# A change to a kernel

A Trainium2 kernel in raw Bass. Each change is traced through the code before it is run; then its result is given, and at the end why.

## The inputs

From the reference program:

~~~python
D_MODEL = 1024
BATCH = 1
SEQ = 512
DEPTH = 1
D_MIX = D_MODEL
D_GROUP = D_MIX // 4
HEAD_DIM = 64
N_HEADS = D_GROUP // HEAD_DIM
Q_BLOCK = 128
RWKV_LORA = 32
CONV_WIDTH = 4
LRU_C = 8.0
RMS_EPS = 1e-6
GN_EPS = 64e-5
N_RWKV_SHIFT = 3 * D_GROUP + 2 * RWKV_LORA
N_IN = 14 * D_GROUP + N_HEADS + 2 * RWKV_LORA
DEPTH_2 = 2
GRID_W = 64
CTX_LEN = 256
N_MIXERS = 4
GROUP_W = D_MODEL // N_MIXERS
MIX_W = N_MIXERS * GROUP_W
N_FOURIER = GROUP_W // HEAD_DIM
N_DIFF = GROUP_W // HEAD_DIM
DIFF_QK = HEAD_DIM // 2
DIFF_V = HEAD_DIM
N_NA = GROUP_W // HEAD_DIM
NA_KH_MAX = 8
NA_KW = 16
N_GMLP = GROUP_W // HEAD_DIM
CHUNK = 128
D_FF = 2816
CONV_W = 3
ROPE_BASE = 10000.0
EPS = 1e-6
IN_W = GROUP_W + 3 * GROUP_W + 3 * GROUP_W + 2 * GROUP_W
_drawn_inputs = setup_inputs
def setup_inputs(seed=0):
    out = dict(first_inputs(seed))
    for name, value in second_inputs(seed + 1).items():
        if name != "x":
            out[name + "_2"] = value
    return out
def setup_inputs(seed=0):
    import zlib
    import numpy as np
    out = dict(_drawn_inputs(seed))
    spreads = {}
    factors = {'rwkv_w2': 8.0,
     'rwkv_a0': 4.527,
     'rwkv_a2': 4.866,
     'rwkv_k_k': 4.205,
     'rwkv_k_a': 3.335,
     'rwkv_ln_g': 4.309,
     'rwkv_ln_b': 8.0,
     'lru_b_a': 8.0,
     'lru_b_x': 8.0,
     'g_mix_2': 8.0,
     'g_ffn_2': 6.663,
     'diff_qn_2': 8.0,
     'diff_kn_2': 8.0,
     'diff_lam_2': 8.0,
     'diff_subln_2': 64.0,
     'na_qn_2': 8.0,
     'na_kn_2': 8.0,
     'na_rpb_2': 64.0,
     'gmlp_norm_2': 8.0,
     'gmlp_b_2': 8.0,
     'ffn_conv_b_2': 7.089}
    for name, (base, spread) in spreads.items():
        noise = np.random.default_rng([zlib.crc32(name.encode()), seed]).standard_normal(out[name].shape)
        drawn = base * np.exp(spread * noise) if base else spread * noise
        out[name] = jnp.asarray(drawn.astype(out[name].dtype))
    for name, factor in factors.items():
        out[name] = (out[name] * factor).astype(out[name].dtype)
    return out
~~~

## The kernel

This version passes the check below. Parts that the changes do not touch are left out, as marked.

~~~python
from contextlib import ExitStack
import numpy as np
import concourse.bass as bass
from concourse import mybir
F32 = mybir.dt.float32
F32R = mybir.dt.float32r
ALU = mybir.AluOpType
ACT = mybir.ActivationFunctionType
AX = mybir.AxisListType.X
ds = bass.ds
P = 128
D = 1024
KD = D // P
S = 512
# ... lines 15 to 19 left out
H = 4
HD = 64
R = 32
# ... lines 23 to 27 left out
PAD = 4
RING = 4
CH = 128
LEVELS = 7
DECAY = float(np.exp(-0.5))
HALF = DECAY * CH / 2
FQ, FK, SQ, SK, RR, RK, RV, MISC, LX, GATE = 0, 2, 4, 6, 8, 10, 12, 14, 15, 17
N1F, N1T = 25, 4
ORDER = (LX, LX + 1, MISC, RK, RK + 1, RR, RR + 1, RV, RV + 1, GATE + 6, GATE + 7, FQ, FQ + 1,
# ... lines 37 to 66 left out
MU_COLUMN = {RR: 0, RR + 1: 1, RK: 2, RK + 1: 3, RV: 4, RV + 1: 5, MISC: 6}
# ... lines 68 to 71 left out
MOD_PAIRS = MOD_UNITS // 2
MOD_PASS = (16, 8)
MOD_ROWS = 32
CONST, CONST_FIRST = {}, {}
# ... lines 76 to 83 stand in the diff
        _table[_name] = (_at, _at + _n)
        _at += _n
PRM = {}
_at = 0
for _name, _n in (("norm_g", KD), ("final_g", KD), ("mu", 7), ("w0", 2), ("a0", 2), ("k_k", 2),
                  ("k_a", 2), ("r_k", 2), ("conv_w", 8), ("conv_b", 2), ("b_a", 2), ("b_x", 2),
                  ("lam", 2), ("b_f", 1), ("c", 2 * KD),
                  ("g_mix", 2 * KD), ("g_ffn", 2 * KD), ("b_ada", 2 * 48), ("conv_b2", 2 * 44),
                  ("conv_w2", 2 * 3 * 44), ("subln", 2), ("dqn", 2), ("dkn", 2), ("nqn", 2), ("nkn", 2),
                  ("gmlp_b", 2 * H)):
    PRM[_name] = (_at, _at + _n)
    _at += _n
NPRM = _at
# ... lines 97 to 109 left out
        self.sem = ctx.enter_context(nc.semaphore(name))
        self.n = 0
        self.base = 0
    def up(self, instruction, by=1):
        instruction.then_inc(self.sem, by)
        self.n += by
        return self.n
def start_phase(K):
    for s in K.signals.values():
        s.base = s.n
# ... lines 120 to 141 left out
    K.met.n = goal
    start_phase(K)
def arena(K, ctx, name, shape, dtype=F32):
    K.serial += 1
    return ctx.enter_context(K.nc.sbuf_tensor(f"{name}_{K.serial}", shape, dtype))
def arena_pair(K, ctx, name, shape):
    return arena(K, ctx, name + "_high", shape, F32R), arena(K, ctx, name + "_low", shape, F32R)
# ... lines 149 to 153 left out
def const(K, name, rows=slice(0, P)):
    if name in CONST:
        a, b = CONST[name]
# ... lines 157 to 162 stand in the diff
def row(K, name, first=0, n=G):
    a = ROW[name][0] + first
    return K.rows_first[:, a:a + n] if a < ROWS_FIRST else K.rows[:, a - ROWS_FIRST:a - ROWS_FIRST + n]
# ... lines 166 to 182 left out
def first_norm(K, src, dst, t, rstd, gain):
# ... lines 184 to 186 left out
    def _(act):
# ... lines 188 to 193 left out
        link(act, K.act_step, act.activation(rstd, K.ps[0][:, :], ACT.Ln, bias=K.eps[:, 0:1], scale=1.0 / D))
        rstd_ready.up(act.activation(rstd, rstd, ACT.Exp, scale=-0.5))
        for k in range(KD):
            act.wait_ge(scaled.sem, scaled.base + k + 1)
            high_ready.up(act.copy(dst[0][:, k, :], t[:, k, :]))
# ... lines 199 to 201 left out
    def _(pe):
        pe.wait_ge(K.signals["loaded"].sem, K.signals["loaded"].n)
        pe.wait_ge(added.sem, added.base + 1)
        stat.up(pe.matmul(K.ps[0][:, :], const(K, "ones"), rstd, start=True, stop=True))
# ... lines 206 to 224 left out
def finish_norm(K, src, dst, parts, t, rstd, extra=None):
# ... lines 226 to 272 left out
def split_moving(K, src, dst, w, units=range(KD)):
# ... lines 274 to 284 left out
def split_high(K, act, i, j, guard=True):
# ... lines 286 to 289 left out
    act.copy(K.w_high[:, q % 2], K.ring[:, q % RING]).then_inc(K.high_split.sem, 1)
def split_low(K, dve, i, j):
    q = K.unit + j
    dve.wait_ge(K.high_split.sem, i * RING + (K.high_split.n + j))
    dve.tensor_tensor(K.w_low[:, q % 2], K.ring[:, q % RING], K.w_high[:, q % 2].bitcast(F32),
                      ALU.subtract).then_inc(K.unit_used.sem, 1)
# ... lines 296 to 298 left out
        split_high(K, act, 0, 0, guard=False)
# ... lines 300 to 328 left out
def unit_part(K, pe, q, j, moving, s, pace=None, order=range(KD)):
    bank, a, b = ((j, 0, S), (4 + j, S, S + C))[s]
# ... lines 331 to 336 left out
def project(K, count, with_ctx, evac_main, evac_ctx, moving, waits=None, paired=False, gather=None, beside=None,
            end=True, order=range(KD)):
    main_free, ctx_free, lat_done = (K.signals[n] for n in ("main_free", "ctx_free", "lat_done"))
    square, gathered, added = (K.signals[n] for n in ("square", "gathered", "added"))
    first = K.unit
# ... lines 342 to 427 left out
def softmax_attention(K, items, neg_lam=None, beside=None, dve_beside=None, act_beside=None,
                      end=True, slots=2, follows=None):
    n_comp = len(items[0]["scores"])
    scored, max_ready, exped, weighted, turned_up, turned_out, mixed, put = (K.signals[n] for n in (
        "scored", "max_ready", "exped", "weighted", "turned_up", "turned_out", "mixed", "put"))
# ... lines 433 to 435 left out
    with ExitStack() as ctx:
# ... lines 437 to 488 left out
                tiles = items[t]["tiles"]
# ... lines 490 to 508 left out
        def _(dve):
            def maxima(t):
                kw, bias = items[t]["kw"], items[t]["bias"]
# ... lines 512 to 517 left out
            def combine(t):
                kw = items[t]["kw"]
# ... lines 520 to 543 left out
        def _(act):
            def exponentials(t):
                kw = items[t]["kw"]
                if t >= depth:
                    act.wait_ge(turned_up.sem, turned_up.base + t - depth + 1)
                for c in range(n_comp):
                    act.wait_ge(max_ready.sem, max_ready.base + t * n_comp + c + 1)
                    exped.up(act.activation(probs[:, t % depth, c, 0:kw], score_tile(t, c, 0, kw), ACT.Exp,
                                            bias=neg_max[:, t, c:c + 1], accum_out=row_sum[:, t, c:c + 1]))
            def copy_turned(t):
# ... lines 554 to 556 left out
                kw = items[t]["kw"]
                turned_out.up(act.copy(turned[:, t % 2, 0:kw], turn_tile(t, 0, kw)))
# ... lines 559 to 568 left out
def to_feature_major(K, y, tiles, put):
    turned_up, put_done = K.signals["turned_up"], K.signals["put"]
    @K.block.tensor
    def _(pe):
        for u in range(2):
            for n, m in enumerate(tiles):
                mm = pe.transpose(K.ps[u][:, n * P:n * P + P], y[:, m, u * P:u * P + P], const(K, "ident"))
            turned_up.up(mm)
    @K.block.vector
    def _(dve):
        for u in range(2):
            dve.wait_ge(turned_up.sem, turned_up.base + u + 1)
            put_done.up(put(dve, u, K.ps[u][:, 0:len(tiles) * P]))
# ... lines 582 to 588 stand in the diff
        for t in range(NT):
            kw = (t + 1) * P
# ... lines 591 to 598 stand in the diff
        modulation_pairs(K, pe, t < len(items))
        turn(pe, t)
    def dve_beside(dve, t):
        normalise(dve, t)
# ... lines 603 to 605 left out
def finish_recurrence(K, p, recurrent, small):
    y, spare, v_tok, bonus = recurrent
    stats, stats2 = small(672, NT * H), small(688, NT * H)
# ... lines 609 to 615 left out
    per_head = lambda ap: ap.unsqueeze(2).to_broadcast([P, NT * H, HD])
    per_tile = lambda ap: ap.unsqueeze(1).to_broadcast([P, NT, G])
    centred, squared, normal, y_done, y_turned, lam_ready, lam_exped = (K.signals[n] for n in (
        "centred", "y_squared", "normal", "y_done", "bank_up", "lam_ready", "lam_exped"))
    def turn(pe, t):
        if t in (10, 11):
# ... lines 622 to 624 left out
            for m in range(NT):
                mm = pe.transpose(K.ps[2 + u][:, m * P:m * P + P], y[:, m, u * P:u * P + P], const(K, "ident"))
# ... lines 627 to 632 left out
    def normalise(dve, t):
        if t == 0:
            link(dve, K.dve_step, dve.tensor_reduce(stats, yh, AX, ALU.add))
            link(dve, K.dve_step, dve.tensor_scalar(stats, stats, 1.0 / HD, None, ALU.mult))
            centred.up(dve.tensor_tensor(yh, yh, per_head(stats), ALU.subtract))
        elif t == 2:
            dve.wait_ge(squared.sem, squared.base + 1)
            centred.up(dve.tensor_reduce(stats2, sqh, AX, ALU.add))
        elif t == 4:
# ... lines 642 to 687 left out
def stick_breaking_attention(K, ctx, p, v, out, parts):
    scored, zed, softp, summed, diff, weighed, mixed, put = (K.signals[n] for n in (
        "scored", "exped", "soft", "summed", "prepared", "weighted", "mixed", "put"))
# ... lines 691 to 748 left out
    def _(act):
# ... lines 750 to 779 left out
        split_high(K, act, 0, 0, guard=False)
        act.wait_ge(put.sem, put.base + H)
# ... lines 782 to 784 left out
    def _(dve):
# ... lines 786 to 794 left out
            softp.up(dve.tensor_tensor(part, part, const(K, "strict_t"), ALU.mult))
# ... lines 796 to 806 left out
        def low(n):
            k = TILE_ORDER[n]
            dve.wait_ge(high_ready.sem, high_ready.base + n + 1)
            low_ready.up(dve.tensor_tensor(parts[1][:, k, :], p[:, GATE + k, PAD:], parts[0][:, k, :].bitcast(F32),
                                           ALU.subtract))
# ... lines 812 to 830 left out
        output(H - 1)
        low(7)
    K.unit_used.n += 1
def recur_and_project(K, pairs, p, v, h, scratch, small):
# ... lines 835 to 840 left out
    fox_gate, fox_soft, bonus_up = sig["fox_gate"], sig["fox_soft"], sig["bonus_up"]
# ... lines 842 to 847 left out
    shifted, low = K.mods_by_row[:, 0], K.mods_by_row[:, 1]
    y = nd[:, :, :].rearrange("p i s -> p (i s)").rearrange("p (c f) -> p c f", c=NT)
    lora, u = small(0, G, slice(0, 64)), small(G, G)
    state = small(2 * G, 2 * HD).rearrange("p (i d) -> p i d", i=2)
# ... lines 852 to 858 stand in the diff
    lru_w = scratch[:, 10].rearrange("p (a b) -> p a b", a=4)
    col = lambda first: p[:, first:first + 2, PAD:PAD + S]
    r, k, vv = col(RR), col(RK), col(RV)
    tok = [x[:, :, :].rearrange("p i s -> p (i s)").rearrange("p (c f) -> p c f", c=NT) for x in (t0, t1, t2, cl)]
    a_tok, b_tok, k_tok, v_tok = tok
    heads = [(e, i) for e in range(2) for i in range(2)]
    wide = lambda ap: ap.unsqueeze(1).to_broadcast([P, 2, P])
    flat = lambda ap: ap.rearrange("p e i t -> p (e i t)")
    four = lambda ap: ap.unsqueeze(1).to_broadcast([P, 4, HD])
    M_BANK, T_BANK, W_BANK = (6, 2), (0, 3), (2, 0)
    STEPS = LEVELS - 1
    rooms = [[scratch[:, n] for n in range(7)],
             [scratch[:, n] for n in range(7, 12)] + [p[:, LX + n, PAD:] for n in range(2)]]
# ... lines 872 to 875 left out
    x_mat = [p[:, RV + b, PAD:PAD + 2 * P].rearrange("p (e i t) -> p e i t", e=2, i=2) for b in range(2)]
    halves = (slice(0, HD), slice(HD, P))
    ta_t = shifted.rearrange("p (b i t) -> p b i t", b=2, i=2)
    w1 = low.rearrange("p (b f) -> p b f", b=2)
    row64 = lambda e: slice(64 * e, 64 * e + HD)
    hcol = lambda e, i: slice(i * P + e * HD, i * P + e * HD + HD)
# ... lines 882 to 890 left out
    def first_high(act, n):
# ... lines 892 to 894 left out
        act.copy(K.w_high[:, n % 2], K.ring[:, q % RING]).then_inc(K.high_split.sem, 1)
    def first_low(dve, n):
# ... lines 897 to 899 left out
        dve.tensor_tensor(K.w_low[:, n % 2], K.ring[:, q % RING], K.w_high[:, n % 2].bitcast(F32),
                          ALU.subtract).then_inc(K.unit_used.sem, 1)
# ... lines 902 to 910 left out
    def _(pe):
        filler = [N_STEADY, 0]
        K.pairs_modulated, K.mods_summed, K.mods_copied = 0, sig["mods_summed"], sig["mods_copied"]
# ... lines 914 to 949 left out
        for j in range(N_STEADY):
# ... lines 951 to 973 left out
            if j == 8:
                pe.wait_ge(kk_out.sem, kk_out.base + 3)
                for c in range(NT):
                    for i in range(2):
                        at = c * H + i * 2
# ... lines 979 to 995 left out
        def produce(c):
# ... lines 997 to 1003 left out
            if c % 2:
                pe.wait_ge(t_out[0].sem, t_out[0].base + c // 2 * LEVELS + 1)
# ... lines 1006 to 1009 left out
            for e in range(2):
                rw = row64(e)
                for n, (l, m) in enumerate(((kk, rate), (rate, kk), (k, kk), (k, r), (rate, r))):
                    for i in range(2):
                        at = (n % 2) * 2 * P + i * P
# ... lines 1015 to 1017 left out
        def level_m(g, lev, b):
# ... lines 1019 to 1021 left out
            pe.wait_ge(t_out[b].sem, t_out[b].base + g * LEVELS + lev)
# ... lines 1023 to 1084 left out
        for g in range(NT // 2):
# ... lines 1086 to 1089 left out
            pe.wait_ge(t_out[1].sem, t_out[1].base + g * LEVELS + 1)
# ... lines 1091 to 1097 left out
            for b in range(2):
                pe.wait_ge(t_out[b].sem, t_out[b].base + (g + 1) * LEVELS)
# ... lines 1100 to 1120 left out
    def _(dve):
        def mix(unit):
            rows = slice(0, 64) if unit == MISC else slice(0, P)
# ... lines 1124 to 1145 left out
        def scan_lru():
# ... lines 1147 to 1150 left out
            for i in range(2):
                dve.tensor_tensor_scan(p[:, LX + i, PAD:], la[:, i], lg[:, i], 0.0, ALU.mult, ALU.add)
        def beside(j):
# ... lines 1154 to 1158 left out
            elif ORDER[j] in MU_COLUMN:
# ... lines 1160 to 1169 left out
            if j == 6:
                dve.wait_ge(K.loaded_rest.sem, K.loaded_rest.n)
                dve.wait_ge(act_out.sem, act_out.base + 1)
                link(dve, K.dve_step, dve.tensor_scalar(nd[:, :, :], nd[:, :, :], -DECAY, None, ALU.mult))
                for i in range(2):
                    ins = dve.tensor_tensor_scan(cl[:, i], const(K, "chunk_keep"), nd[:, i], 0.0, ALU.mult, ALU.add)
                link(dve, K.dve_step, ins)
                kk_out.up(dve.tensor_tensor(nd[:, :, :], cl[:, :, :], nd[:, :, :], ALU.subtract))
# ... lines 1178 to 1191 left out
            if j == 3:
                link(dve, K.dve_step, dve.tensor_scalar(gate, gate, prm(K, "b_f", rows=gate_rows), None, ALU.add))
                fox_gate.up(dve.tensor_scalar(gate_abs, gate, -1.0, None, ALU.mult))
# ... lines 1195 to 1201 stand in the diff
                dve.wait_ge(act_out.sem, act_out.base + 2)
                link(dve, K.dve_step, dve.tensor_tensor(kk[:, :, :], kk[:, :, :], t0[:, :, :], ALU.mult))
                link(dve, K.dve_step, dve.tensor_tensor(rate[:, :, :], rate[:, :, :], kk[:, :, :], ALU.mult))
# ... lines 1205 to 1208 left out
            if j in (10, 11):
                for n in (0, 2) if j == 10 else (4, 6):
                    dve.wait_ge(turned_up.sem, turned_up.base + n + 1)
# ... lines 1212 to 1217 stand in the diff
                    dve.tensor_tensor(lru_gate, p[:, LX + i, PAD:], lru_gate, ALU.mult)
        def take_products(c):
            g, b = divmod(c, 2)
# ... lines 1221 to 1226 left out
            for e in range(2):
                for rows in halves:
                    ins = dve.tensor_copy(a_mat[b][rows, 0, e], prod(0, e)[rows, :, rows])
            taken.up(ins)
            for e in range(2):
                dve.tensor_copy(a_mat[b][halves[1], 1, e], prod(0, e)[halves[1], :, halves[0]])
                for rows in halves:
                    mask = const(K, "level0_t")[rows].unsqueeze(1).to_broadcast([HD, 2, HD])
                    ins = dve.tensor_tensor(t_two[b][rows, 0, e], prod(1, e)[rows, :, rows], mask, ALU.mult)
            dve.wait_ge(taken.sem, taken.base + c + 1)
            ins = dve.tensor_tensor(both(t_two[b][:, 1]), both(a_mat[b][:, 0]), four(const(K, "level")[:, 0:HD]), ALU.mult)
            link(dve, K.dve_step, ins)
            for which in range(2):
                dve.tensor_tensor(both(t_two[b][:, which]), both(t_two[b][:, which]), four(const(K, "ident_half")), ALU.add)
            if g == 0:
                dve.memset(t_t[b][halves[1], :, :, 0:HD], 0.0)
            for e in range(2):
                dve.tensor_tensor(ak_t[b][:, e], prod(2, e), wide(const(K, "strict_t")), ALU.mult)
                dve.tensor_tensor(rk_t[b][:, e], prod(3, e), wide(const(K, "incl_t")), ALU.mult)
                ins = dve.tensor_tensor(rb_t[b][:, e], prod(4, e), wide(const(K, "incl_t")), ALU.mult)
                if e == 1:
                    t_out[b].up(ins)
        def add_level(g, lev, b):
# ... lines 1250 to 1256 left out
            if lev == STEPS - 1:
                dve.wait_ge(t_out[b].sem, t_out[b].n)
                for rows in halves:
# ... lines 1260 to 1315 left out
    def _(act):
# ... lines 1317 to 1365 left out
        def beside(j):
            if j == 0:
                lru_softplus()
                sig["conditioned"].up(act.activation(K.cond[:, :, MOD_ROWS - 2:MOD_ROWS],
                                                     prm(K, "c", 0, 2 * KD).rearrange("p (s k) -> p k s", s=2), ACT.Silu))
            elif j == 2:
                low_rank()
            elif j == 3:
                lru_gates()
            elif j == 4:
                lru_rates()
            elif j == 5:
                square_kk()
                decay_gates()
            elif j == 6:
                lru_roots()
            elif j == 7:
                exp_and_log(act)
                act.wait_ge(fox_gate.sem, fox_gate.base + 1)
                for func, scale, bias in ((ACT.Abs, 1.0, 0.0), (ACT.Exp, -1.0, 0.0)):
# ... lines 1386 to 1391 stand in the diff
                    turned_out[1].up(act.copy(tok[n // 2][:, :, P:2 * P],
                                              K.ps[n % 4][:, :].rearrange("p (c f) -> p c f", c=NT)))
        def finish(j):
            act.wait_ge(K.unit_done.sem, done(j))
            to, bank = p[:, ORDER[j], PAD:PAD + S], bank_of(j)[:, :]
            if ORDER[j] >= GATE:
                fill_free.up(act.activation(to, bank, ACT.Silu))
            elif ORDER[j] in (FQ, FQ + 1):
                fill_free.up(act.activation(to, bank, ACT.Identity, scale=HD ** -0.5))
            else:
                fill_free.up(act.copy(to, bank))
# ... lines 1403 to 1407 left out
        for m in range(NT):
# ... lines 1409 to 1412 left out
            tile_out.up(act.copy(v[:, m, :], K.ps[m][:, :]))
# ... lines 1414 to 1419 left out
        for g in range(NT // 2):
# ... lines 1421 to 1424 left out
            for lev in range(1, LEVELS):
                n = g * STEPS + lev - 1
                for b in range(2):
# ... lines 1428 to 1430 left out
                    rows = slice(0, HD if lev == STEPS else P)
                    m_out[b].up(act.copy(flat(m_mat[b][:, 0])[rows], K.ps[M_BANK[b]][rows, 0:2 * P]))
# ... lines 1433 to 1438 left out
    K.unit = K.unit_used.n = FIRST_ENTRIES
    K.high_split.n = N1T + len(ORDER)
# ... lines 1441 to 1443 left out
def modulation_pairs(K, pe, n):
    for _ in range(min(n, MOD_PAIRS - K.pairs_modulated)):
# ... lines 1446 to 1452 left out
        at = MOD_ROWS - 2 - 2 * row_group
# ... lines 1454 to 1477 left out
    first, groups = ((0, MOD_PASS[0]), (MOD_PASS[0], MOD_PASS[1]))[which]
# ... lines 1479 to 1492 left out
        for n, (name, at) in enumerate((("g_mix", KD), ("g_ffn", 4 * KD))):
# ... lines 1494 to 1498 left out
def modulated_norm(K, layer, which, with_ctx, h, t, rstd, sums, gain=None, eps=None, extra=None):
# ... lines 1500 to 1505 left out
    base = K.signals["low_ready"].n
# ... lines 1507 to 1518 left out
    first = jobs[0][0]
# ... lines 1520 to 1548 left out
    first, base = K.unit, K.unit_done.base
# ... lines 1550 to 1557 left out
        for b, tiles in enumerate(counts):
# ... lines 1559 to 1588 left out
        for b, tiles in enumerate(counts):
# ... lines 1590 to 1614 left out
        for b, tiles in enumerate(counts):
# ... lines 1616 to 1634 left out
def differential_attention(K, layer, ctx_out, p, v, y, h, sq, rs):
    items = []
    for tiles, key_tiles, key0 in ((range(NT), range(MT), 0), (range(NT, MT), range(NT, MT), S))[:1 + ctx_out]:
        kw = len(key_tiles) * P
# ... lines 1639 to 1650 left out
    first, done_base = K.unit, K.unit_done.base
# ... lines 1652 to 1654 left out
    bank = K.ps[7]
# ... lines 1656 to 1713 left out
    for tiles in (range(NT), range(NT, MT))[:1 + ctx_out]:
# ... lines 1715 to 1729 left out
    bank = K.ps[7]
# ... lines 1731 to 1747 left out
        first, last, w = parts[part]
# ... lines 1749 to 1801 left out
        first, last, w = parts[part]
# ... lines 1803 to 1820 left out
        for at, summed, rstd, n in ((1, uv_summed, uv_rstd, 0), (3, y_summed, y_rstd, 1)):
# ... lines 1822 to 1827 left out
            act.wait_ge(K.signals["put"].sem, K.signals["put"].base)
# ... lines 1829 to 1835 left out
    softmax_attention(K, items, None, pe_beside, dve_beside, act_beside, slots=4, follows=K.signals["normed"])
def feed_forward(K, layer, with_ctx, sums, out):
# ... lines 1838 to 1840 left out
    first = K.unit
# ... lines 1842 to 1844 left out
    with ExitStack() as ctx:
# ... lines 1846 to 1855 left out
        put, ctx_put, high_ready, low_ready, out_done, ctx_out_done = (K.signals[n] for n in (
            "put", "ctx_put", "high_ready", "low_ready", "out_done", "ctx_out_done"))
# ... lines 1858 to 1882 left out
        def _(act):
# ... lines 1884 to 1887 left out
            def unit(i, j):
# ... lines 1889 to 1891 left out
                if isinstance(i, int) and (i, j) == (TURNS - 1, 2):
                    act.wait_ge(K.conv_step.sem, products + 10 * i + 5)
                    act.copy(mv[0][0][:, :, 0:W], hidden(0)).then_inc(high_ready.sem, 1)
            in_turns(act, 2 * KF, unit, True)
            split_high(K, act, TURNS - 1, RING + 1)
            act.copy(mv[1][0][:, :, 0:W], hidden(1)).then_inc(high_ready.sem, 1)
        @K.block.vector
        def _(dve):
            def convolve(i, j):
# ... lines 1901 to 1905 left out
                at = 1 + 5 * (j // 2) + 2 * (j % 2)
                for tap in range(3):
                    if tap:
                        dve.wait_ge(K.conv_step.sem, i * STEPS + (K.conv_step.base + at + tap))
# ... lines 1910 to 1935 left out
            def low_part(n):
                dve.wait_ge(high_ready.sem, ahead_high + n + 1)
                dve.tensor_tensor(mv[n][1][:, :, 0:W], hidden(n), mv[n][0][:, :, 0:W].bitcast(F32),
                                  ALU.subtract).then_inc(low_ready.sem, 1)
            STEPS = 10
# ... lines 1941 to 1949 left out
        first, half, more = K.unit, KF // 2, layer == 0
# ... lines 1951 to 1991 left out
        def _(act):
            def each(i, j, n):
                if j > 1:
                    act.wait_ge(K.unit_done.sem, i * RING + (K.unit_done.base + j - 1))
                    act.copy(mv[j % 2][0][:, :, 0:W], hidden(n)).then_inc(high_ready.sem, 1)
# ... lines 1997 to 2023 left out
        def _(dve):
            def each(i, j, n):
                if j > 1:
                    dve.wait_ge(high_ready.sem, i * RING + (high_ready.base + j + 1))
                    dve.tensor_tensor(mv[j % 2][1][:, :, 0:W], hidden(n), mv[j % 2][0][:, :, 0:W].bitcast(F32),
                                      ALU.subtract).then_inc(low_ready.sem, 1)
# ... lines 2030 to 2095 left out
SIGNALS = ("met", "act_step", "dve_step", "conv_step", "unit_used", "loaded_late", "unit_done", "high_split",
# ... lines 2097 to 2101 left out
           "conditioned", "lru_conv", "lru_gated", "lru_taken", "lru_rate", "lru_done", "rwkv_ready", "fill_free", "fox_gate", "fox_soft", "centred", "normal", "y_done", "lam_ready", "lam_exped", "mod_turned", "mod_copied", "bonus_up", "x_again", "gathered", "extra_rstd", "out_done", "ctx_out_done", "x_slice0", "x_slice1", "x_slice2", "x_slice3", "pair_done", "loaded", "padded", "tile_out", "ctx_tile_out", "swapped", "roped",
           "moved", "lat_done", "bank_up", "bank_free", "lambda_ready", "y_squared", "y_summed", "y_rstd", "uv_squared", "uv_summed",
           "uv_rstd", "z_ready", "mods_summed", "mods_copied", "loaded_tables", "loaded_rest", "stored")
N_UNITS = N1F + N1T + KD + MOD_UNITS + 2 * (N2F + 8 + KD + 44 + 22)
def build(nc, dram):
    with ExitStack() as ctx:
        K = Kit()
        K.nc, K.serial, K.unit = nc, 0, 0
        K.signals = {n: Signal(nc, ctx, n) for n in SIGNALS}
        K.met, K.unit_used, K.loaded_late = (K.signals[n] for n in ("met", "unit_used", "loaded_late"))
        K.unit_done, K.high_split = K.signals["unit_done"], K.signals["high_split"]
        K.act_step, K.dve_step, K.conv_step = (K.signals[n] for n in ("act_step", "dve_step", "conv_step"))
        K.slot_full = [Signal(nc, ctx, f"slot_full{j}") for j in range(RING)]
        K.na_values = nc.dram_tensor("na_values", (S, G), F32).ap()
        K.w_units, K.lru_w_dram, K.lora_dram = dram["w_units"], dram["lru_w"], dram["lora"]
        sb = lambda name, shape: ctx.enter_context(nc.sbuf_tensor(name, shape, F32))
        K.psum = ctx.enter_context(nc.psum_tensor("psum", [P, 8 * S], F32))
        K.ps = [K.psum[:, j * S:(j + 1) * S] for j in range(8)]
        K.ring = sb("ring", [P, RING, KD * P])
        K.xT = sb("xT", [P, KD, S + C])
        K.w_high, K.w_low = arena_pair(K, ctx, "unit", [P, 2, KD * P])
        K.cst = sb("constants", [P, width(CONST)])
        K.prm = sb("parameters", [P, NPRM])
        K.rows = sb("row_parameters", [P, NROW - ROWS_FIRST])
        K.sums = sb("sums", [P, S + C])
        K.final = sb("final", [P, 2, KD])
        K.x_slice = [K.signals[f"x_slice{n}"] for n in range(4)]
        K.mods = sb("mods", [P, 2, 6 * KD, 2])
        K.gains = sb("gains", [P, 2, 2, 2, KD])
        scal = sb("scalars", [P, 8])
        K.eps, K.gn_eps, K.one, K.half, K.minus_half, K.eps_squared = (scal[:, j:j + 1] for j in range(6))
        K.neg_lam = scal[:, 6:8]
# ... lines 2134 to 2139 stand in the diff
        loaded, K.loaded_rest = K.signals["loaded"], K.signals["loaded_rest"]
        @K.block.scalar
        def _(act):
# ... lines 2143 to 2147 left out
        def _(pool):
            for at, value in ((K.eps, EPS), (K.gn_eps, GN_EPS), (K.one, 1.0), (K.half, HALF),
                              (K.minus_half, -HALF), (K.eps_squared, EPS * EPS)):
                pool.memset(at, value)
# ... lines 2152 to 2156 left out
        K.unit_done.n = 1
        meet(K)
        @K.block.gpsimd
        def _(pool):
# ... lines 2161 to 2163 left out
            for dst, src in ((K.cst_first[:, :], dram["constants_first"]),
                             (K.rows[:, :], dram["row_parameters"][:, ROWS_FIRST:]),
                             (K.rows_first[:, :], dram["row_parameters"][:, 0:ROWS_FIRST])):
                K.loaded_rest.up(pool.dma_start(dst, src), 16)
        sums, plain = first_block(K, dram)
# ... lines 2169 to 2171 left out
def first_block(K, dram):
    with ExitStack() as ctx:
        p = arena(K, ctx, "p", [P, N1F, PAD + S])
        v = arena(K, ctx, "v", [P, NT, 2 * G])
        main = lambda first, n: p[:, first:first + n, PAD:PAD + S]
        scratch = K.xT[:, :, :].rearrange("p k s -> p (k s)").rearrange("p (n s) -> p n s", s=S)
        small = lambda at, n, rows=slice(0, P): K.sums[rows, at:at + n]
        with ExitStack() as room:
            pairs = [arena(K, room, n, [P, 2, S]) for n in (
# ... lines 2181 to 2209 left out
        one = lambda n: 1.0
# ... lines 2211 to 2213 left out
        project(K, KD, False, add_to_x, None, parts, (pace,), gather=gather, end=False, order=TILE_ORDER,
                beside=lambda dve, n: finish_modulation(K, dve) if n == 0 else None)
    return [(K.sums[:, 0:S], added.n - 2), (K.sums[:, S:S + C], added.n)], (plain[:, :], added.n - 1)
def gated(p, group):
    def put(dve, u, psum, r=slice(0, P), c=slice(0, S)):
        gate = p[r, GATE + 2 * group + u, PAD + c.start:PAD + c.stop]
        return dve.tensor_tensor(gate, psum, gate, ALU.mult)
# ... lines 2221 to 2227 left out
        sums = mixers(K, layer, layer == 0, dram, sums, plain if layer == 0 else None)
        sums = feed_forward(K, layer, layer == 0, sums, dram["out"])
# ... lines 2230 to 2321 left out
        one = lambda n: 1.0
# ... lines 2323 to 2330 left out
def constant_tables():
    tables = [np.zeros((P, width(x)), np.float32) for x in (CONST, CONST_FIRST)]
    i, j = np.arange(P)[:, None], np.arange(P)[None, :]
    def put(name, value):
        a, b = CONST.get(name) or CONST_FIRST[name]
        tables[name not in CONST][:, a:b] = value
    put("ident", i == j)
    put("ones", 1.0)
    put("block32", i // 32 == j // 32)
    put("block64", i // 64 == j // 64)
    put("tri_ge", i >= j)
    put("causal_add", np.where(j > i, NEG, 0.0))
    put("stick_big", np.where(i >= j, -NEG, 0.0))
# ... lines 2344 to 2353 stand in the diff
    for n in range(LEVELS):
        level[:, n] = (i // 2 ** n == j // 2 ** n + 1) & (i // 2 ** n % 2 == 1)
    half = lambda m: np.concatenate([m[:HD, :HD], m[HD:, HD:]])
    put("level", np.concatenate([half(level[:, n]) for n in range(LEVELS - 1)], axis=1))
    put("level0_t", half(level[:, 0].T))
    put("ident_half", half(np.eye(P)))
    put("chunk_keep", np.arange(S)[None, :] % CH != 0)
    d = np.arange(HD)
    angle = 2 * np.pi * np.outer(d, d) / HD
    two = lambda m: np.kron(np.eye(2), m)
    put("dft64", np.concatenate([two(np.cos(angle)), -two(np.sin(angle))], axis=1))
    return tables
def dft_table():
    n = np.arange(S)
    angle = 2 * np.pi * (np.outer(n, n) % S) / S
    both = np.stack([np.cos(angle), np.sin(angle)])
    return np.ascontiguousarray(both.reshape(2, NT, P, S).transpose(2, 0, 1, 3)).astype(np.float32)
def rope_table():
    freqs = 10000.0 ** (-np.arange(8, dtype=np.float32) / 8)
    t = np.arange(S)
    angle = np.concatenate([(t // 64)[None, :] * freqs[:, None], (t % 64)[None, :] * freqs[:, None]])
    full = np.tile(angle, (8, 1))
    return np.stack([np.cos(full), np.sin(full)], axis=1).astype(np.float32)
def tile_units(w):
    n = w.shape[1] // P
    return w.reshape(KD, P, n, P).transpose(2, 1, 0, 3).reshape(n, P, KD * P)
def token_units(w):
    return w.reshape(4, 2, P, S).transpose(0, 2, 1, 3).reshape(4, P, 2 * S)
def down_units(w):
    w = w.reshape(KF // 2, 2, P, 2, 4, P)
    return w.transpose(3, 0, 2, 1, 4, 5).reshape(KF, P, 8 * P)
def lay_out(a):
    cols = lambda w, at, n: w[:, at:at + n]
    g = G
    w1 = a["w_in"][0]
    at = {n: o for n, o in zip(("fq", "fk", "fv", "fg", "ff", "sq", "sk", "sv", "sg", "rw", "rg", "lx", "lg"),
                               np.cumsum([0, g, g, g, g, H, g, g, g, g, 3 * g + 2 * R, g, g]))}
# ... lines 2391 to 2398 stand in the diff
    units = np.concatenate(units)
    mods = np.concatenate([token_units(cols(a["w_ada_2"][l], n, S)) for l in range(2) for n in range(0, 6 * D, S)])
    units = [units[n:n + 1] if kind == "unit" else mods[2 * n:2 * n + 2] for kind, n in FIRST_STREAM]
    units += [mods[2 * len(PAIR_AT):], tile_units(a["w_out"][0])]
    for l in range(2):
        w = a["w_in_2"][l]
        fo, dq, dk, dv, nq, nk, nv, gu, gv = (cols(w, n * g, g) for n in range(9))
        units.append(tile_units(np.concatenate([dk, dq], axis=1)))
        units += [token_units(np.concatenate(both, axis=1)) for both in ((dv, nv), (gu, gv))]
        units.append(tile_units(np.concatenate([nk, nq, fo], axis=1)))
        units.append(tile_units(a["w_out_2"][l]))
        up = a["ffn_up_2"][l].reshape(D, 2, KF, P).transpose(0, 2, 1, 3).reshape(D, 2 * FF)
        units += [tile_units(up), down_units(a["ffn_down_2"][l])]
    w_units = np.concatenate(units)
    prm_table = np.zeros((P, NPRM), np.float32)
    def put(name, values, col=0):
        f = PRM[name][0] + col
        v = np.asarray(values).reshape(-1, P)
        prm_table[:, f:f + len(v)] = v.T
    for name, src in (("norm_g", "norm_g"), ("w0", "rwkv_w0"), ("a0", "rwkv_a0"), ("k_k", "rwkv_k_k"),
                      ("k_a", "rwkv_k_a"), ("r_k", "rwkv_r_k"), ("conv_w", "lru_conv_w"), ("conv_b", "lru_conv_b"),
                      ("b_a", "lru_b_a"), ("b_x", "lru_b_x"), ("lam", "lru_lambda"), ("final_g", "final_g"),
                      ("g_mix", "g_mix_2"), ("g_ffn", "g_ffn_2"), ("b_ada", "b_ada_2"),
                      ("conv_w2", "ffn_conv_2"), ("conv_b2", "ffn_conv_b_2"), ("c", "c_2")):
# ... lines 2423 to 2429 stand in the diff
    put("gmlp_b", a["gmlp_b_2"])
    row_table = np.concatenate([a["rwkv_ln_g"][0], a["rwkv_ln_b"][0],
                                a["gmlp_norm_2"].ravel(), a["diff_lam_2"].ravel()])
    row_table = np.ascontiguousarray(np.broadcast_to(row_table, (P, NROW)))
    lru_w = np.zeros((P, 4, P), np.float32)
# ... lines 2435 to 2438 left out
    lora = np.concatenate([a["rwkv_w2"][0], a["rwkv_a2"][0]])
    rpb = a["na_rpb_2"]
    rows = np.arange(8)
    place = lambda columns: (np.repeat(rows, len(columns)), np.tile(columns, 8))
    shifted = [np.arange(8 + 16 * t, 24 + 16 * t) for t in range(3)] + [np.r_[0:8, 56:64]]
    bias = np.zeros((P, 2, H, 3, 2 * P), np.float32)
    for kind, block in enumerate((0, 1, 3)):
        q_row, q = (x[:, None] for x in place(np.arange(16 * block, 16 * block + 16)))
        k_row, k = (np.concatenate(x)[None, :] for x in zip(*(place(shifted[t]) for t in ((block - 1) % 4, block))))
# ... lines 2448 to 2450 left out
        bias[:, :, :, kind] = np.where(inside, entry, np.float32(NEG)).transpose(2, 0, 1, 3)
    constants, constants_first = constant_tables()
    tokens = lambda x: np.ascontiguousarray(x.reshape(-1, KD, P).transpose(2, 1, 0))
    return {
        "x": tokens(a["x"][0]), "ctx": tokens(a["ctx_2"][0]), "w_units": w_units,
        "constants": constants, "constants_first": constants_first, "parameters": prm_table, "row_parameters": row_table,
        "lru_w": lru_w.reshape(P, -1), "lora": np.ascontiguousarray(lora), "dft": dft_table(), "rope": rope_table(),
# ... lines 2458 to 2460 left out
def kernel(**inputs):
# ... lines 2462 to 2470 left out
    return out.transpose(2, 1, 0).reshape(1, S, D)
~~~

## The check

Each version is built for the chip and then run in the instruction-level simulator with its race detector on. The run must end, and the outputs must be finite and agree with the reference within bounds. A version can fail by a data race, a semaphore race, a deadlock, NaN or inf, wrong values, a read of memory that it has not written, or a refusal by the build. The simulator fills memory that was never written with NaN and refuses most reads of bytes that still belong to an earlier tile. The race detector takes semaphore waits and drains, with what follows from them, as order. Queue order serves between TensorE's matmuls and transposes, except in the row-tile case below; on another engine it does not order a compute instruction's write after an earlier compute instruction's read, whatever the distance. It also counts as data races, when nothing orders them, two engines on one PSUM bank and 32-partition quadrant, reads included; two matmuls from different row tiles of one tiling mode into one bank and quadrant; and two Pool instructions in which different Q7 cores both read or both write the same 16 partitions, the cores being counted from each operand's start partition. A wait on an engine's compute instruction covers its earlier compute instructions. Most reads of SBUF or PSUM bytes last written under another tensor's name are refused, padding included.

## Change 1, to the kernel above

~~~diff
--- before.py
+++ after.py
@@ -76,8 +76,8 @@
 for _table, _entries in (
         (CONST, (("ident", P), ("ones", P), ("block32", P), ("block64", P), ("rope_swap", P),
                  ("dft64", 2 * P))),
-        (CONST_FIRST, (("tri_ge", P), ("causal_add", P), ("stick_big", P), ("strict_t", P), ("incl_t", P),
-                       ("head_row", H * P), ("head_pair", 2), ("fold", MOD_ROWS), ("level", (LEVELS - 1) * HD), ("level0_t", HD), ("ident_half", HD),
+        (CONST_FIRST, (("tri_ge", P), ("stick_big", P), ("causal_add", P), ("strict_t", P), ("incl_t", P),
+                       ("head_row", H), ("head_pair", 2), ("fold", MOD_ROWS), ("level", (LEVELS - 1) * HD), ("level0_t", HD), ("ident_half", HD),
                        ("chunk_keep", S)))):
     _at = 0
     for _name, _n in _entries:
@@ -157,6 +157,9 @@
         return K.cst[rows, a:b]
     a, b = CONST_FIRST[name]
     return K.cst_first[rows, a:b]
+def rounded(K, name, rows=slice(0, P), col=0):
+    at = {"ident": 0, "causal_add": 1, "head_row": 2}[name] * P + col
+    return K.cst_round[rows, at:at + P]
 def prm(K, name, col=0, n=1, rows=slice(0, P)):
     a = PRM[name][0] + col
     return K.prm[rows, a:a + n]
@@ -582,7 +585,7 @@
     meet(K)
 def forgetting_attention(K, p, v, y, put, recurrent, small):
     turn, turned, normalise, normal_act = finish_recurrence(K, p, recurrent, small)
-    gate_rows = slice(64, 96)
+    gate_rows = slice(64, P)
     items = []
     for h in range(H):
         i, r = h // 2, slice(64 * (h % 2), 64 * (h % 2) + HD)
@@ -591,8 +594,8 @@
             q = p[r, FQ + i, PAD + t * P:PAD + t * P + P]
             items.append(dict(
                 scores=[[[(q, p[r, FK + i, PAD:PAD + kw], 0, kw),
-                          (const(K, "head_row", gate_rows)[:, h * P:h * P + P], p[gate_rows, MISC, PAD:PAD + kw], 0, kw),
-                          (const(K, "ident"), const(K, "causal_add"), t * P, P)]]],
+                          (rounded(K, "head_row", gate_rows, h * P), K.fox_gate[gate_rows, 0:kw], 0, kw),
+                          (rounded(K, "ident"), rounded(K, "causal_add"), t * P, P)]]],
                 kw=kw, tiles=range(t + 1), bias=None,
                 v=lambda m, h=h: v[:, m, h * HD:h * HD + HD], out=y[:, t, h * HD:h * HD + HD]))
     def pe_beside(pe, t):
@@ -852,7 +855,7 @@
     decay_end = small(640, 2 * NT).rearrange("p (i c) -> p i c", i=2)
     one_less, s8, softplus = small(648, 2), small(650, 2), small(652, 4)
     bonus = small(656, NT * H).rearrange("p (c h) -> p c h", c=NT)
-    gate_rows = slice(64, 64 + H)
+    gate_rows, gate_parts = slice(64, 96 + H), slice(64, P)
     gate, gate_abs, gate_min = p[gate_rows, MISC, PAD:], scratch[gate_rows, 11], low[gate_rows, :]
     xc, lr, lg, la, th = (scratch[:, n:n + 2] for n in range(0, 10, 2))
     rkr = xc
@@ -1195,7 +1198,7 @@
             if j == 8:
                 dve.wait_ge(fox_soft.sem, fox_soft.base + 1)
                 link(dve, K.dve_step, dve.tensor_scalar(gate_min, gate, 0.0, -1.0, ALU.min, ALU.mult))
-                dve.tensor_tensor_scan(gate, gate_min, gate_abs, 0.0, ALU.add, ALU.add)
+                fox_gate.up(dve.tensor_tensor_scan(gate, gate_min, gate_abs, 0.0, ALU.add, ALU.add))
             if j == 9:
                 dve.wait_ge(bonus_up.sem, bonus_up.base + 1)
                 dve.tensor_copy(bonus, K.ps[4][:, 0:NT * H].rearrange("p (c h) -> p c h", c=NT))
@@ -1212,6 +1215,8 @@
                     turned_out[0].up(dve.tensor_copy(tok[n // 2][:, :, 0:P],
                                                      K.ps[n % 4][:, :].rearrange("p (c f) -> p c f", c=NT)))
             if j == 12:
+                dve.wait_ge(fox_soft.sem, fox_soft.base + 2)
+                dve.tensor_tensor(K.fox_gate[96:P, :], p[96:P, MISC, PAD:], K.fox_gate[96:P, :].bitcast(F32), ALU.subtract)
                 taken_by(dve, DVE_TAKES + 1)
                 for i in range(2):
                     lru_gate = p[:, GATE + 6 + i, PAD:]
@@ -1386,6 +1391,14 @@
                     link(act, K.act_step, act.activation(gate_abs, gate_abs, func, scale=scale))
                 fox_soft.up(act.activation(gate_abs, gate_abs, ACT.Ln, bias=K.one[gate_rows, 0:1]))
                 decays()
+            elif j == 9:
+                act.wait_ge(fox_gate.sem, fox_gate.base + 2)
+                fox_soft.up(act.copy(K.fox_gate[gate_parts, :], p[gate_parts, MISC, PAD:]))
+                act.wait_ge(K.loaded_rest.sem, K.loaded_rest.n)
+                act.copy(K.cst_round[:, 0:P], const(K, "ident"))
+                act.copy(K.cst_round[:, P:2 * P], const(K, "causal_add"))
+                act.copy(K.cst_round[:, 2 * P:].rearrange("p (h n) -> p h n", h=H),
+                         const(K, "head_row").unsqueeze(2).to_broadcast([P, H, P]))
             elif j in (10, 11):
                 for n in (1, 3) if j == 10 else (5, 7):
                     act.wait_ge(turned_up.sem, turned_up.base + n + 1)
@@ -2134,6 +2147,8 @@
         first = ctx.enter_context(ExitStack())
         K.cst_first = arena(K, first, "constants_first", [P, width(CONST_FIRST)])
         K.rows_first = arena(K, first, "row_parameters_first", [P, ROWS_FIRST])
+        K.cst_round = arena(K, first, "constants_rounded", [P, (2 + H) * P], F32R)
+        K.fox_gate = arena(K, first, "forget_gate_parts", [P, S], F32R)
         K.cond = arena(K, first, "cond", [P, KD, 2 * MOD_ROWS - 2])
         K.mods_by_row = arena(K, first, "mods_by_row", [P, 2, S])
         K.block = ctx.enter_context(nc.Block())
@@ -2344,10 +2359,7 @@
     put("strict_t", i < j)
     put("incl_t", i <= j)
     put("rope_swap", np.where(i // 32 == j // 32, np.where(i == j + 16, -1.0, np.where(i == j - 16, 1.0, 0.0)), 0.0))
-    head_row = np.zeros((P, H, P))
-    for h in range(H):
-        head_row[64 + h, h] = 1.0
-    put("head_row", head_row.reshape(P, -1))
+    put("head_row", (i >= 64) & (i % 32 == np.arange(H)[None, :]))
     put("head_pair", i // 64 == np.arange(2)[None, :])
     put("fold", i % MOD_ROWS == np.arange(MOD_ROWS)[None, :])
     level = np.zeros((P, LEVELS, P))
@@ -2391,8 +2403,8 @@
     rw = at["rw"]
     blocks = {n: cols(w1, at[n], g) for n in ("fq", "fk", "fv", "fg", "sq", "sk", "sv", "sg", "rg", "lx", "lg")}
     blocks.update(rr=cols(w1, rw, g), rk=cols(w1, rw + g, g), rv=cols(w1, rw + 2 * g, g))
-    blocks["misc"] = np.concatenate([cols(w1, rw + 3 * g, 2 * R), cols(w1, at["ff"], H),
-                                     np.zeros((D, P - 2 * R - H), np.float32)], axis=1)
+    gates = np.concatenate([cols(w1, at["ff"], H), np.zeros((D, 32 - H), np.float32)], axis=1)
+    blocks["misc"] = np.concatenate([cols(w1, rw + 3 * g, 2 * R), gates, gates], axis=1)
     units = [token_units(np.concatenate([blocks["fv"], blocks["sv"]], axis=1))]
     units.append(tile_units(np.concatenate([blocks[n] for n in (
         "lx", "misc", "rk", "rr", "rv", "lg", "fq", "fk", "sq", "sk", "fg", "sg", "rg")], axis=1)))
@@ -2423,7 +2435,8 @@
         put(name, a[src])
     put("c", a["c_ctx_2"], KD)
     put("mu", np.concatenate([a["rwkv_mu"][0], np.zeros(64, np.float32)]))
-    prm_table[64:64 + H, PRM["b_f"][0]] = a["b_forget"][0]
+    for first in (64, 96):
+        prm_table[first:first + H, PRM["b_f"][0]] = a["b_forget"][0]
     for name, src, n in (("dqn", "diff_qn_2", 4), ("dkn", "diff_kn_2", 4), ("nqn", "na_qn_2", 2), ("nkn", "na_kn_2", 2),
                          ("subln", "diff_subln_2", 2)):
         put(name, np.tile(a[src], (1, n)))
~~~

### Trace

1. Hunks in order.
- Constants: `causal_add` and `stick_big` swap places; `head_row` shrinks from H*P = 512 to 4 columns.
- `rounded`: a view into `K.cst_round` at column 0, 128 or 256 + col.
- `forgetting_attention`: gate rows 64..127; the second and third score matmuls take `cst_round` and `K.fox_gate` (F32R).
- `recur_and_project`: `gate_rows` becomes 64..99, `gate_parts` 64..127.
- DVE j == 8: the scan increments `fox_gate`.
- DVE j == 12: waits `fox_soft` base+2, subtracts into `K.fox_gate[96:128]`.
- ACT j == 9: waits `fox_gate` base+2, copies into `K.fox_gate[64:128]`, fills `cst_round`.
- `build`: two new arenas.
- Host: new `head_row`, gate columns doubled in `misc`, `b_f` at rows 64 and 96.

2. Constant layout. `put` and `const` look up by name, so the swap moves no reader. `head_row` is `(i >= 64) & (i % 32 == h)`: shape [128, 4], ones at rows 64+h and 96+h. Four columns match the table entry. Later entries shift left by 508 columns and are also addressed by name.

3. Values. `misc` is 64 + 32 + 32 = 128 columns, with gates at rows 64..67 and 96..99 and zeros at 68..95 and 100..127. `b_f` sits at 64..67 and 96..99 and is zero elsewhere. Both copies of the gate get the same cumulative sum g. ACT writes `fox_gate` rows 64..127 = round(p). DVE overwrites rows 96..127 with p − round(p). The selector for head h sums row 64+h and row 96+h: high + low = g. For h = 3 the view is columns 256 + 384 = 640..767 of 768, which is in range. Do the unselected rows carry NaN? Rows 68..95 start at 0: Abs 0, Exp 1, Ln(1+1) = 0.693, and the scan reaches about 355 at column 511, which is finite. Rows 100..127 stay at the projected zeros. Zero times a finite value adds nothing.

4. Widened gate rows. `gate_abs = scratch[64:100, 11]` is written at j == 3 by `tensor_scalar(gate_abs, gate, -1.0, ...)` over the same slice that ACT then reads. `gate_min = low[64:100, :]` is written at j == 8 before the scan and linked by `dve_step`. `K.one[64:100]` is covered by the memset of `scal[:, 2:3]`. All operands start at partition 64. Do rows 68..99 of `low` or `scratch[:, 11]` belong to someone else at that time? `w1 = low...` and `rooms` belong to the later recurrence; `lru_w` is `scratch[:, 10]`. The modulation's use of `mods_by_row` is left out. The new rows lie under the same instructions, with the same waits, as rows 64..67.

5. Semaphore `fox_gate`. Increments: DVE j == 3 (base+1) and DVE j == 8 (base+2), both from one strict-FIFO queue. Waits: ACT j == 7 for +1 and ACT j == 9 for +2. Could the scan's increment meet the +1 wait? The scan follows `wait_ge(fox_soft, base + 1)`, which ACT raises only after passing its +1 wait. Each value therefore has one producer.

6. Semaphore `fox_soft`. Increments: the Ln at ACT j == 7 (+1) and the copy at ACT j == 9 (+2). Waits: DVE j == 8 for +1 and DVE j == 12 for +2. The +2 increment needs `fox_gate` +2, which comes after DVE's +1 wait. The values are unambiguous.

7. Deadlock. Chain: DVE 3 → ACT 7 → DVE 8 → ACT 9 → DVE 12. Does DVE at j == 8, before the scan, need anything ACT issues after its j == 9 wait? The printed waits ahead of the scan are `fox_soft` +1 and, at j == 6, `act_out` +1. The `act_out` +2 wait comes in DVE j == 9, after the scan. PE's j == 8 wait on `kk_out` base+3 depends on DVE steps that are partly left out. Every new edge points from a lower j to a higher one. `loaded_rest` is a Pool DMA count issued before `first_block`, so `.n` = 48 above its start is final when traced. No cycle appears in the printed lines.

8. The copy at ACT j == 9. It reads `p[64:128, MISC]`. Rows 64..99 were last written by the scan, covered by `fox_gate` +2. Rows 100..127 were written by DVE's `tensor_copy` for MISC (`ORDER[2]`). DVE read that tile at j == 3 behind a wait that is left out, and the scan comes later on DVE, so the order follows through `fox_gate`. `mix(MISC)` writes only rows 0..63. `K.fox_gate` is a new arena with this copy as its first access.

9. The subtract at DVE j == 12. It reads and writes `fox_gate[96:128]` after `fox_soft` +2, the increment on the copy itself. Its read of `p[96:100, MISC]` comes after its own scan; the chain scan → `fox_gate` +2 → copy → `fox_soft` +2 orders that. Both inputs start at partition 96, so the cross-quadrant hang in the Trainium skill's "VectorE: DVE Perf Modes" does not apply. The form (F32R out, F32 in, bitcast F32 in) is that of `split_low` and `low`.

10. The three `cst_round` copies. `ident` lives in `K.cst`, loaded under `loaded`; ACT's `first_norm` work waits on `stat`, raised by a PE matmul behind `loaded`. `causal_add` and `head_row` live in `cst_first`, behind the added `loaded_rest` wait. The destinations 0..127, 128..255 and 256..767 are disjoint and cover the tensor on all 128 partitions. The broadcast steps 0 on the last dimension of a source only, with dimension 0 intact.

11. Readers on PE. The copies and the subtract carry no increment. Are they ordered before `forgetting_attention` reads them? ACT later raises `m_out`, DVE later raises `t_out`, and PE waits on `t_out` up to `(g + 1) * LEVELS`. A wait on an engine's compute instruction covers its earlier compute instructions, so the subtract is ordered. The ACT side depends on waits on `m_out` or a phase meeting in lines left out. The old reader of the un-incremented scan crossed the same boundary.

12. Matmul tiling. Head 0: q on rows 0..63, gate on rows 64..127, ident on 128 rows, all into one bank. Are these two row tiles of one mode? The old gate matmul had 32 rows, a different mode from q's 64. The new one has 64 rows. For even h, q is row tile (0) and the gate is row tile (64), both 64×128, writing columns 0..kw of the same score bank and all four quadrants. For odd h both are at row 64, the same tile. The Trainium skill's "PSUM — Partial Sum Buffer" states that different row tiles may not access one bank at once and that software must synchronise them. Queue order does not serve here. The lines issuing the score matmuls are left out; the diff adds no wait between the list's first and second entries, and under the old shapes no pair in this list shared a mode across tiles. Item 0 (h = 0, t = 0, kw = 128) has this pair.

13. Legality and space. Each matmul keeps both operands in one dtype; widths 128..512 are whole tiles. SBUF grows by 3072 + 2048 − 2032 = 3088 bytes per partition, and the total cannot be formed.

14. Weighing. Values, semaphores and first writes close. One fault remains: the q·k matmul on rows 0..63 and the gate matmul on rows 64..127 enter the same bank back to back, on every schedule, from the first item. A refusal for space or for F32R at partition 64 would come earlier, but no printed line shows one. The forecast is a PSUM bank conflict reported as a data race in `forgetting_attention`.

Verdict before the run: it fails with a data race (chance of passing: 30 in 100).

### Result

The version failed with a data race.

~~~text
PsumBankConflict: PSUM bank conflict (core 0): PE WRITE(psum) and the earlier PE WRITE(psum) both use PSUM bank 0, partitions 0-31, and nothing orders them: the earlier instruction is PE instruction #1548 and engine PE is only synchronized with PE instructions through #1547. PSUM collision: two Tensor Engine matmuls from different row tiles (stationary operands at SBUF partitions 0 and 64, tiling mode 64x128) write the same PSUM bank quadrant (partitions 0-127 and 0-127) without ordering. The PE array runs different row tiles of one tiling mode concurrently; on trn2 this is NRT error 1004 (PSUM_COLLISION) at 4 or more fp32 columns per matmul and silently wrong sums at 1-2 columns.
Prior Instruction I-2802 :  PE Matmult out=[dt.float32@psum_set:[[4096, 128], [1, 128]]] in=[dt.float32@p_9_set+1036:[[12900, 64], [1, 128]], dt.float32@p_9_set+4:[[12900, 64], [1, 128]]] start_tensor_calc=True stop_tensor_calc=False tile_size=(64, 128) tile_position=(0, 0) 
Current Instruction I-2803 :  PE Matmult out=[dt.float32@psum_set:[[4096, 128], [1, 128]]] in=[dt.float32r@forget_gate_parts_6_set+32768:[[512, 64], [1, 128]], dt.float32r@constants_rounded_5_set+49408:[[768, 64], [1, 128]]] start_tensor_calc=False stop_tensor_calc=False tile_size=(64, 128) tile_position=(64, 0) 
~~~

## Trying a fix

Step 12 found this fault. I-2802 is the q matmul, stationary rows from partition 0, and I-2803 the gate matmul on `forget_gate_parts` from partition 64; both run in mode 64x128 and write bank 0, and PE is synchronized only through #1547. Making the gate matmul 128 rows removes the shared mode for every even head.

~~~diff
--- before.py
+++ after.py
@@ -586,5 +586,5 @@
 def forgetting_attention(K, p, v, y, put, recurrent, small):
     turn, turned, normalise, normal_act = finish_recurrence(K, p, recurrent, small)
-    gate_rows = slice(64, P)
+    gate_rows = slice(0, P)
     items = []
     for h in range(H):
@@ -1394,10 +1394,11 @@
             elif j == 9:
                 act.wait_ge(fox_gate.sem, fox_gate.base + 2)
-                fox_soft.up(act.copy(K.fox_gate[gate_parts, :], p[gate_parts, MISC, PAD:]))
                 act.wait_ge(K.loaded_rest.sem, K.loaded_rest.n)
+                act.copy(K.fox_gate[0:HD, :], const(K, "chunk_keep", slice(0, HD)))
                 act.copy(K.cst_round[:, 0:P], const(K, "ident"))
                 act.copy(K.cst_round[:, P:2 * P], const(K, "causal_add"))
                 act.copy(K.cst_round[:, 2 * P:].rearrange("p (h n) -> p h n", h=H),
                          const(K, "head_row").unsqueeze(2).to_broadcast([P, H, P]))
+                fox_soft.up(act.copy(K.fox_gate[gate_parts, :], p[gate_parts, MISC, PAD:]))
             elif j in (10, 11):
                 for n in (1, 3) if j == 10 else (5, 7):
~~~

The gate matmul leaves mode 64x128 and is followed by the 128-row `ident` matmul. `head_row` is zero on rows 0 to 63, and `chunk_keep` puts finite 0 and 1 there, so the scores keep their value. The increment now follows all ACT copies, so `fox_soft` base+2, then `t_out`, orders them before PE. No count or space changes. The remaining risk is a later fault in left-out lines or a bound on values. Chance of passing: 82 in 100.

The patched version passed the check.

The run confirms that the full-height gate matmul passes, with bounded outputs; the patched version was not run on a chip. It cures the fault and keeps the change's aim. Moving the `fox_soft` increment last adds order: the subtract at j == 12 now also waits for the `cst_round` copies. It adds no wait for `loaded_rest` in effect, since DVE already waits for that at j == 6. Odd heads needed no repair, since the operands of both the q and the gate matmul start at partition 64.

## Why change 1 failed

The Trainium skill's "PSUM — Partial Sum Buffer" gives the rule: TensorE writes from different row tiles of one tiling mode into one bank and quadrant collide. Before the change `slice(64, 96)` made the gate matmul 32 rows, a mode that the 64-row q matmul does not share. A chip would be harmed by the failing version: that page reports error 1004 from 4 fp32 columns up, and these matmuls write 128.

The trace in hindsight. Step 12 decided it, naming the pair, the mode and the first item. One statement in step 7 is incomplete: the printed waits ahead of the scan also include `dve.wait_ge(K.loaded_rest.sem, K.loaded_rest.n)` at j == 6, which waits on Pool DMAs and so leaves the cycle argument as it was.

Several steps rested on left-out lines: step 4 (other users of `low`), step 7 (48 counts only the three printed DMAs), step 8 (DVE's wait at j == 3), step 10 (ACT's wait on `stat`), step 11 (ACT's copies before PE) and step 12 (no wait between score matmuls, now confirmed).

The failing run reached simulation, so the build accepted the 3088 extra bytes and F32R operands at partition 64. The patched version puts the `fox_soft` increment after ACT's copies at j == 9, so its pass does not test step 11's question of whether they were ordered before PE without it.

To carry over. When a change alters the partition range of a matmul's operands, recompute the tiling mode and the row tile for it and for the other matmuls that write the same PSUM bank, here for even and odd heads. Writes from different row tiles of one tiling mode into one bank and quadrant need a wait or an explicit drain between them, a shape that gives another mode or the same row tile, or separate banks or quadrants.
